# A change to a kernel

A Trainium2 kernel in Tile for eight cores. Each change is traced through the code before it is run; then its result is given, and at the end why.

## The inputs

From the reference program:

~~~python
D_MODEL = 1024
BATCH = 1
SEQ = 512
DEPTH = 2
HEAD_DIM = 64
ROPE_DIM = HEAD_DIM // 4
ROPE_THETA = 500000.0
Q_BLOCK = 128
LN_EPS = 1e-5
DIFF_HEADS = 4
NSA_HEADS = 8
NSA_KV_HEADS = 2
NSA_CMP_LEN = 32
NSA_CMP_STRIDE = 16
NSA_CMP_HIDDEN = 256
NSA_SEL_LEN = 64
NSA_TOPK = 8
NSA_WINDOW = 512
NSA_Q_BLOCK = 64
NSA_N_BRANCH = 3
NSA_BIG = 1e4
NEG = -1e30
FOX_HEADS = D_MODEL // HEAD_DIM
FOX_WIDTH = FOX_HEADS * HEAD_DIM
D_FF = 4 * D_MODEL
ALPHA = (2 * DEPTH) ** 0.25
BETA = (8 * DEPTH) ** -0.25
N_EVEN = (DEPTH + 1) // 2
N_ODD = DEPTH // 2
DIFF_QK = DIFF_HEADS * 2 * HEAD_DIM
DIFF_V = DIFF_HEADS * 2 * HEAD_DIM
NSA_Q = NSA_HEADS * HEAD_DIM
NSA_KV = NSA_KV_HEADS * HEAD_DIM
EVEN_SPLITS = (DIFF_QK, DIFF_QK, DIFF_V, NSA_Q, NSA_KV, NSA_KV, NSA_KV, NSA_KV, NSA_KV, NSA_KV, NSA_HEADS * NSA_N_BRANCH)
EVEN_COLS = sum(EVEN_SPLITS)
EVEN_MIX = DIFF_V + NSA_Q
ODD_SPLITS = (FOX_WIDTH, FOX_WIDTH, FOX_WIDTH, FOX_HEADS)
ODD_COLS = sum(ODD_SPLITS)
def setup_float32(seed: int = 0) -> dict:
    key = jax.random.key(0)
    ks = jax.random.split(key, 16)
    def nrm(k, shape, scale):
        return jax.random.normal(k, shape, jnp.float32) * scale
    return {
        'x': nrm(ks[0], (BATCH, SEQ, D_MODEL), 1.0),
        'ln_gain': 1.0 + nrm(ks[1], (DEPTH, 2, D_MODEL), 0.02),
        'ln_bias': nrm(ks[2], (DEPTH, 2, D_MODEL), 0.02),
        'mlp_w_up': nrm(ks[3], (DEPTH, D_MODEL, D_FF), D_MODEL ** -0.5),
        'mlp_w_down': nrm(ks[4], (DEPTH, D_FF, D_MODEL), BETA * D_FF ** -0.5),
        'w_in_even': nrm(ks[5], (N_EVEN, D_MODEL, EVEN_COLS), D_MODEL ** -0.5),
        'w_out_even': nrm(ks[6], (N_EVEN, EVEN_MIX, D_MODEL), BETA * EVEN_MIX ** -0.5),
        'diff_lambda': nrm(ks[7], (N_EVEN, 4, HEAD_DIM), 0.1),
        'diff_subln': 1.0 + nrm(ks[8], (N_EVEN, 2 * HEAD_DIM), 0.02),
        'nsa_pe': nrm(ks[9], (N_EVEN, 2, NSA_CMP_LEN, HEAD_DIM), 0.1),
        'nsa_cmp_w1': nrm(ks[10], (N_EVEN, 2, NSA_CMP_LEN * HEAD_DIM, NSA_CMP_HIDDEN), (NSA_CMP_LEN * HEAD_DIM) ** -0.5),
        'nsa_cmp_b1': nrm(ks[11], (N_EVEN, 2, NSA_CMP_HIDDEN), 0.02),
        'nsa_cmp_w2': nrm(ks[12], (N_EVEN, 2, NSA_CMP_HIDDEN, HEAD_DIM), NSA_CMP_HIDDEN ** -0.5),
        'w_in_odd': nrm(ks[13], (N_ODD, D_MODEL, ODD_COLS), D_MODEL ** -0.5),
        'fox_f_bias': jnp.linspace(1.0, 6.0, FOX_HEADS, dtype=jnp.float32)[None, :] + nrm(ks[14], (N_ODD, FOX_HEADS), 0.1),
        'w_out_odd': nrm(ks[15], (N_ODD, FOX_WIDTH, D_MODEL), BETA * FOX_WIDTH ** -0.5),
    }
def setup_float32(seed=0):
    import zlib
    import numpy as np
    out = dict(_drawn_inputs(seed))
    spreads = {}
    factors = {'diff_subln': 24.001, 'nsa_pe': 31.159, 'nsa_cmp_b1': 54.095, 'nsa_cmp_w1': 2.972}
    for name, (base, spread) in spreads.items():
        noise = np.random.default_rng([zlib.crc32(name.encode()), seed]).standard_normal(out[name].shape)
        drawn = base * np.exp(spread * noise) if base else spread * noise
        out[name] = __import__('jax').numpy.asarray(drawn.astype(out[name].dtype))
    for name, factor in factors.items():
        out[name] = (out[name] * factor).astype(out[name].dtype)
    return out
def setup_inputs():
    return {k: jnp.asarray(v).astype(jnp.bfloat16) for k, v in setup_float32(0).items()}
~~~

## The kernel

This version passes the check below. Parts that the changes do not touch are left out, as marked.

~~~python
import numpy as np
import ml_dtypes
from concourse import mybir
import concourse.bass as bass
BF = mybir.dt.bfloat16
F32 = mybir.dt.float32
AF = mybir.ActivationFunctionType
OP = mybir.AluOpType
AX = mybir.AxisListType
RG = [list(range(8))]
ALPHA = 4.0 ** 0.25
EPS = 1e-5
LAM_INIT = 0.2
NEG = -1e30
def input_shard_spec():
    m = ("core_a", "core_b", "hbm")
    return {
        "mlp_w_up": (None, None, m),
        "mlp_w_down": (None, m, None),
        "w_out_odd": (None, m, None),
    }
def _consts():
    c = {}
    i128 = np.arange(128)
    ident = np.eye(128)
# ... lines 26 to 37 left out
    for h in range(2):
        for s in range(3):
            selh[s * 2 + h, h, :] = 1.0
    c["cb"] = np.concatenate([ident, causal, idstack128, bdmask, ones, cm.reshape(128, 128), selh.reshape(128, 256)], 1).astype(ml_dtypes.bfloat16)
    tri = (i128[:, None] <= i128[None, :]).astype(np.float32)
    blk8 = ((i128[:, None] // 8) == (i128[None, :] // 8)).astype(np.float32)
    inv = 500000.0 ** (-np.arange(8, dtype=np.float32) / 8)
    perm = np.zeros((128, 128), np.float32)
    for g in range(2):
        for d in range(8):
# ... lines 48 to 78 left out
        st = np.zeros((128, 256))
# ... lines 80 to 101 left out
def kernel(tc, ins, outs):
    nc = tc.nc
    V, S, G, T, D = nc.vector, nc.scalar, nc.gpsimd, nc.tensor, nc.sync
# ... lines 105 to 111 left out
    from contextlib import ExitStack
    es = ExitStack()
    pool = es.enter_context(tc.sbuf_pool(name="per", bufs=1))
    wk = es.enter_context(tc.sbuf_pool(name="wk", bufs=2))
    pmm = es.enter_context(tc.psum_pool(name="pmm", bufs=4))
    ppt = es.enter_context(tc.psum_pool(name="ppt", bufs=2))
    pac = es.enter_context(tc.psum_pool(name="pac", bufs=2))
    uid = [0]
    def per(shape, dt, name):
        return pool.tile(shape, dt, name=name)
    def wt(shape, dt, tag, bufs=2):
        uid[0] += 1
        return wk.tile(shape, dt, name=f"{tag}_{uid[0]}", tag=tag, bufs=bufs)
    def mmt(shape=(128, 512), dt=F32):
        uid[0] += 1
        return pmm.tile(list(shape), dt, name=f"mm{uid[0]}", tag="mm", padded_shape=None)
    def ptt(shape=(128, 512), dt=F32):
        uid[0] += 1
        return ppt.tile(list(shape), dt, name=f"pt{uid[0]}", tag="pt")
    def act_(shape=(128, 512), dt=F32):
        uid[0] += 1
        return pac.tile(list(shape), dt, name=f"ac{uid[0]}", tag="ac")
    def mm(o, l, r, start=True, stop=True, **kw):
        T.matmul(o, l, r, start=start, stop=stop, **kw)
    def xchg(dst, src, stream, **kw):
        with tc.collective(replica_groups=RG, shared_outs=[dst], sems=1, stream=stream) as cc:
            inc = cc.remote_dma_broadcast_einops(dst, src, remote_sem=cc.sems[0], **kw)
            cc.wait_inc(cc.sems[0], inc, acquire=[dst])
    def dma(out, in_, after=None):
        i = D.dma_start(out=out, in_=in_)
        if after is not None:
            tc.add_manual_dep(i.ins, after.ins.name, mybir.DependencyInfo(mybir.DependencyClass.Sync, mybir.DependencyReason.DATA), reason="pace loads")
        return i
    cb = per([128, 960], BF, "cb")
    dma(out=cb[:, 0:128], in_=dcb[:, 0:128])
    xr = per([128, 4, 1024], BF, "xr")
    for b in range(4):
        dma(out=xr[:, b, :], in_=ins["x"][0, 128 * b:128 * b + 128, :])
# ... lines 150 to 152 left out
    def wcol(w, off, n):
        return w[:, bass.ds(off, n)].rearrange("(j p) c -> p j c", p=128)
# ... lines 155 to 157 left out
    dma(out=wp1[:, :, 256:320], in_=wcol(we, pid * 64 + 1536, 64))
    dma(out=wp1[:, :, 320:384], in_=wcol(we, pid * 64 + 2304, 64))
    pf = per([128, 260], F32, "pf")
    dma(out=pf[:], in_=dpf[bass.ds(pid, 1), :, :].rearrange("o p f -> (o p) f"))
    dma(out=wp2[:, :, 128:192], in_=wcol(we, dh * 64 + 2048, 64))
    dma(out=wp2[:, :, 192:195], in_=wcol(we, pid * 3 + 2816, 3))
    dma(out=wp1[:, :, 0:128], in_=wcol(we, dh * 128, 128))
    dma(out=wp1[:, :, 128:256], in_=wcol(we, dh * 128 + 512, 128))
    pb = per([128, 512], BF, "pb")
    dma(out=pb[:], in_=dpb[bass.ds(pid, 1), :, :].rearrange("o p f -> (o p) f"))
    dma(out=cb[:, 128:960], in_=dcb[:, 128:960])
# ... lines 169 to 172 left out
    dma(out=per_[:], in_=ins["nsa_pe"][0][bass.ds(kv, 1)].rearrange("o (m i) d -> (o m) (i d)", i=2))
    b1 = per([128, 1], BF, "b1")
    dma(out=b1[:], in_=ins["nsa_cmp_b1"][0][bass.ds(kv, 1), bass.ds(hh * 128, 128)].rearrange("o h -> h o"))
    w2 = per([128, 64], BF, "w2")
    dma(out=w2[:], in_=ins["nsa_cmp_w2"][0][bass.ds(kv, 1), bass.ds(hh * 128, 128), :].rearrange("o h d -> (o h) d"))
    for q in range(4):
        dma(out=w1[:, 4 * q:4 * q + 4, :], in_=w1v[:, 4 * q:4 * q + 4, :])
    dma(out=wp2[:, :, 0:128], in_=wcol(we, dh * 128 + 1024, 128))
    cf = per([128, 710], F32, "cf")
    dma(out=cf[:, 384:582], in_=dcf[:, 384:582])
    lamr = per([128, 4, 64], BF, "lamr")
    dma(out=lamr[:], in_=ins["diff_lambda"][0].rearrange("a b -> (a b)").partition_broadcast(128).rearrange("p (a b) -> p a b", a=4))
    subl = per([128, 1], BF, "subl")
    dma(out=subl[:], in_=ins["diff_subln"][0].rearrange("(d o) -> d o", o=1))
    lnr = per([64, 128], BF, "lnr")
    dma(out=lnr[0:32, :], in_=ins["ln_gain"].rearrange("l i (j p) -> (l i j) p", p=128))
    dma(out=lnr[32:64, :], in_=ins["ln_bias"].rearrange("l i (j p) -> (l i j) p", p=128))
# ... lines 190 to 192 left out
    for l in range(2):
        wup.append(per([128, 8, 512], BF, f"wup{l}"))
        wdn.append(per([128, 4, 1024], BF, f"wdn{l}"))
    def load_out0(after):
        dma(out=wod[:], in_=ins["w_out_even"][0][bass.ds(dh * 128, 128), :], after=after)
        for g in range(2):
            dma(out=won[64 * g:64 * g + 64, :], in_=ins["w_out_even"][0][bass.ds(pid * 64 + 512, 64), :], after=after)
    def load_up(l, after):
        u = ins["mlp_w_up"][l].rearrange("(j p) f -> p j f", p=128)
        for q in range(4):
            dma(out=wup[l][:, 2 * q:2 * q + 2, :], in_=u[:, 2 * q:2 * q + 2, :], after=after)
    def load_dn(l, after):
        d = ins["mlp_w_down"][l].rearrange("(k p) f -> p k f", p=128)
        for q in range(4):
            dma(out=wdn[l][:, q, :], in_=d[:, q, :], after=after)
    wo_ = ins["w_in_odd"][0]
    wq1 = per([128, 8, 128], BF, "wq1")
    wk1 = per([128, 8, 128], BF, "wk1")
    wv1 = per([128, 8, 130], BF, "wv1")
    fbr = per([128, 2], BF, "fbr")
    wo1 = per([128, 1024], BF, "wo1")
    g2r = per([128, 128], BF, "g2r")
    b2r = per([128, 128], BF, "b2r")
    def load_l1(after):
        dma(out=wq1[:], in_=wcol(wo_, pid * 128, 128), after=after)
        dma(out=wk1[:], in_=wcol(wo_, pid * 128 + 1024, 128), after=after)
        dma(out=wv1[:, :, 0:128], in_=wcol(wo_, pid * 128 + 2048, 128), after=after)
        dma(out=wv1[:, :, 128:130], in_=wcol(wo_, pid * 2 + 3072, 2), after=after)
        dma(out=fbr[:], in_=ins["fox_f_bias"][0][bass.ds(pid * 2, 2)].partition_broadcast(128), after=after)
        dma(out=cf[:, 0:384], in_=dcf[:, 0:384], after=after)
        dma(out=cf[:, 582:710], in_=dcf[:, 582:710], after=after)
        dma(out=wo1[:], in_=ins["w_out_odd"][0], after=after)
        for t_, nm in ((g2r, "ln_gain"), (b2r, "ln_bias")):
            dma(out=t_[:], in_=ins[nm][1, 1].rearrange("(b c) -> b c", c=128).partition_broadcast(16), after=after)
    ident = cb[:, 0:128]
    causal = cb[:, 128:256]
    idstack = cb[:, 256:320]
# ... lines 230 to 235 left out
    tri = cf[:, 0:128]
    onesf = cf[:, 128:256]
    blk8 = cf[:, 256:384]
# ... lines 239 to 243 left out
    identf = cf[:, 582:710]
# ... lines 245 to 268 left out
    KT = per([128, 2, 512], BF, "KT")
# ... lines 270 to 277 left out
    G.memset(hT_[:], 0.0)
    def proj(p, w, c0, n, b0, nb):
        for b in range(b0, b0 + nb):
            for j in range(8):
                mm(p[:, b - b0], xT[:, j, 128 * b:128 * b + 128], w[:, j, c0:c0 + n], start=(j == 0), stop=(j == 7), skip_group_check=True)
    def rope(dst, src, ct, st, shp):
        rt = wt(shp, F32, "rt")
        rs = wt(shp, F32, "rs")
# ... lines 286 to 289 left out
    def l0_B():
        p = mmt((128, 4, 2, 64))
        proj(p[:].rearrange("p b h d -> p b (h d)"), wp1, 256, 128, 0, 4)
        S.copy(qB[:], p[:])
        rope(qB, p[:], ctabs, stabs, [128, 4, 2, 16])
# ... lines 295 to 302 left out
        for b0 in (0, 2):
# ... lines 304 to 308 left out
    def l0_C():
        p = mmt((128, 4, 128))
        proj(p[:], wp2, 0, 128, 0, 4)
        S.copy(dV[:], p[:])
    def l0_xB():
        p = ptt((128, 4, 128))
        for b in range(4):
            for g in range(2):
                mm(p[64 * g:64 * g + 64, b, :], qB[:, b, 0, :], ident, skip_group_check=True)
        V.tensor_scalar(nQT[:], p[:], gmk8, None, OP.mult)
# ... lines 319 to 334 left out
    def l0_kvx():
        xchg(kvall[:], qB[:, :, 1, :], "s0", repeat="R p b f -> S p b R f")
    def l0_kT():
        for br in range(2):
            p = ptt((128, 4, 128), BF)
            for b in range(4):
                T.transpose(p[:, b, :], kvall[:, b, 4 * br:4 * br + 2, :].rearrange("p r f -> p (r f)"), ident)
            (S.copy if br else V.tensor_copy)(KT[:, br, :], p[:].rearrange("p b q -> p (b q)"))
    def l0_cmp():
# ... lines 344 to 356 left out
        S.activation(u, u, AF.Exp, scale=-2.0 * 0.7978845608028654)
# ... lines 358 to 363 left out
        xchg(ccall[:], csend[:], "s1", repeat="R p f -> S p R f")
    def l0_cmp2():
        sm = wt([128, 2, 32], F32, "csm")
        V.tensor_reduce(sm[:], ccall[:].rearrange("p (k r) n -> p k n r", k=2), AX.X, OP.add)
        p = ptt((128, 32))
        mm(p[:], perm, sm[:, 0, :])
        a = wt([128, 32], F32, "ca")
        V.tensor_tensor(a[:], p[:], skc, OP.mult)
        b_ = wt([128, 32], F32, "cb_")
        V.tensor_tensor(b_[:], sm[:, 0], ckc, OP.mult)
        V.tensor_tensor(kcT[:], a[:], b_[:], OP.add)
        V.tensor_copy(vcT[:, 0:31], sm[:, 1, 0:31])
        p3 = ptt((32, 128), BF)
        T.transpose(p3[:], vcT[:], ident)
        V.tensor_copy(vc[0:32, :], p3[:])
    def softmax(ps, n, tag, nrow=128):
        nm = wt([128, 1], F32, "nm", 4)
        V.tensor_reduce(nm[:], ps, AX.X, OP.max, negate=True)
        P = wt([128, 512], BF, tag, 3)
        sm = wt([128, 1], F32, "sm", 4)
        S.activation(P[:, 0:n], ps, AF.Exp, bias=nm[:], accum_out=sm[:])
        return P, sm
    oDT = [per([128, 256], BF, f"oDT{h}") for h in range(2)]
    oNT = [per([128, 256], BF, f"oNT{h}") for h in range(2)]
    od = [per([128, 128], BF, f"od{h}") for h in range(2)]
    def l0_diff(h):
        po = act_((128, 128))
        for t in range(2):
            b = 2 * h + t
            n = 128 * (b + 1)
            ps = mmt()
            mm(ps[:, 0:n], Qbd[:, b, :], dKT[:, 0:n], stop=False)
            mm(ps[:, n - 128:n], ident, maskd, start=False)
            P, sm = softmax(ps[:, 0:n], n, "P")
            w = wt([128, 1], F32, "w", 4)
            V.reciprocal(w[:], sm[:])
            dg = wt([128, 64], BF, "dgd")
            V.tensor_scalar(dg[:], idstack, w[:], lamv[:], OP.mult, OP.mult)
            pt = ptt((128, 4, 64))
            for k in range(b + 1):
                mm(pt[:, k, :], P[:, 128 * k:128 * k + 128], dg[:])
            pts = wt([128, 4, 64], BF, "ptd")
            V.tensor_copy(pts[:, 0:b + 1, :], pt[:, 0:b + 1, :])
            for k in range(b + 1):
                mm(po[64 * t:64 * t + 64, :], pts[:, k, :], dV[:, k, :], start=(k == 0), stop=(k == b), skip_group_check=True)
        sq = wt([128, 128], F32, "dsq")
        ss = wt([128, 1], F32, "dss")
        S.activation(sq[:], po[:], AF.Square, accum_out=ss[:])
        lg = wt([128, 1], F32, "dlg")
        S.activation(lg[:], ss[:], AF.Ln, scale=1.0 / 128, bias=epst[:])
        S.activation(lg[:], lg[:], AF.Exp, scale=-0.5)
        V.tensor_scalar(od[h][:], po[:], lg[:], None, OP.mult)
        pt = ptt((128, 256))
        mm(pt[:], od[h][:], selt)
        V.tensor_scalar(oDT[h][:], pt[:], subc[:], None, OP.mult)
    def l0_nsa(h):
        po = act_((128, 2, 128))
        pend = []
        for t in range(2):
            b = 2 * h + t
            n = 128 * (b + 1)
            e1 = egate[:, b, :]
            for br in range(2):
                ps = mmt()
                mm(ps[:, 0:n], nQT[:, b, :], KT[:, br, 0:n], stop=False)
                mm(ps[:, n - 128:n], ident, causal, start=False)
                P, sm = softmax(ps[:, 0:n], n, "P")
                w = wt([128, 1], F32, "w", 4)
                V.tensor_tensor(w[:], sm[:], e1[:, 1 + br:2 + br], OP.mult)
                V.reciprocal(w[:], w[:])
                dg = wt([128, 128], BF, "dg", 3)
                V.tensor_scalar(dg[:], ident, w[:], None, OP.mult)
                pt = ptt((128, 4, 128))
                for k in range(b + 1):
                    mm(pt[:, k, :], P[:, 128 * k:128 * k + 128], dg[:])
                pts = wt([128, 4, 128], BF, "pts", 3)
                if br == 0:
                    V.tensor_copy(pts[:, 0:b + 1, :], pt[:, 0:b + 1, :])
                else:
                    S.copy(pts[:, 0:b + 1, :], pt[:, 0:b + 1, :])
                for k in range(b + 1):
                    mm(po[:, t, :], kvall[:, k, 4 * br + 2:4 * br + 4, :].rearrange("p r f -> p (r f)"), pts[:, k, :],
                       start=(br == 0 and k == 0), stop=False, skip_group_check=True)
            ps = mmt((128, 32))
            mm(ps[:], nQT[:, b, :], kcT[:], stop=False)
            mm(ps[:], ident, cmask[:, b, :], start=False)
            nm = wt([128, 1], F32, "nm", 4)
            V.tensor_reduce(nm[:], ps[:], AX.X, OP.max, negate=True)
            Pc = wt([128, 128], BF, "Pc")
            G.memset(Pc[:], 0.0)
            sm = wt([128, 1], F32, "sm", 4)
            S.activation(Pc[:, 0:32], ps[:], AF.Exp, bias=nm[:], accum_out=sm[:])
            w = wt([128, 1], F32, "w", 4)
            V.tensor_tensor(w[:], sm[:], e1[:, 0:1], OP.mult)
            V.reciprocal(w[:], w[:])
            dg = wt([128, 128], BF, "dg", 3)
            V.tensor_scalar(dg[:], ident, w[:], rv[:, b:b + 1], OP.mult, OP.mult)
            pt = ptt((128, 128))
            mm(pt[:], Pc[:], dg[:])
            pts = wt([128, 128], BF, "ptc")
            V.tensor_copy(pts[:], pt[:])
            mm(po[:, t, :], vc[:], pts[:], start=False, stop=True, skip_group_check=True)
        LAST["nsa"] = V.tensor_copy(oNT[h][:], po[:].rearrange("p t q -> p (t q)"))
    LAST = {}
    send = {}
    recv = {}
    def evac_send(sd, j0, ps, eng):
        o = sd[:].rearrange("p s (k a) -> p k s a", a=16)[:, 2 * j0:2 * j0 + 4, :, :]
        i = ps.rearrange("p j (t s a) -> p (j t) s a", t=2, s=8)
        if eng == 0:
            V.tensor_copy(o, i)
        else:
            S.copy(o, i)
    def out_proj(l, h):
        sd = wt([128, 8, 256], BF, "sd", 2)
        rc = wt([128, 8, 256], BF, "rc", 2)
        for jj in range(4):
            ps = mmt((128, 2, 256))
            for i in range(2):
                j = 2 * jj + i
                js = slice(128 * j, 128 * j + 128)
                if l == 0:
                    mm(ps[:, i, :], wonm[:, js], oNT[h][:], stop=False, skip_group_check=True)
                    mm(ps[:, i, :], wod[:, js], oDT[h][:], start=False, skip_group_check=True)
                else:
                    mm(ps[:, i, :], wo1[:, js], oFT[h][:], skip_group_check=True)
            evac_send(sd, 2 * jj, ps[:], jj % 2)
        xchg(rc[:], sd[:], f"s{h}", rearrange="R p S f -> S p R f")
        recv[("o", l, h)] = rc
    def ln_stage(l, i, h, rc, resin, name):
        pz = act_((128, 256))
        for r in range(8):
            mm(pz[:], ident, rc[:, r, :], start=(r == 0), stop=(r == 7))
        z = wt([128, 8, 32], F32, "z")
        V.scalar_tensor_tensor(z[:].rearrange("p j u -> p (j u)"), resin[:].rearrange("p j t a -> p (j t a)"), ALPHA, pz[:], OP.mult, OP.add)
        zs = wt([128, 8, 2, 32], BF, "zs")
        S.activation(zs[:, :, 1, :], z[:], AF.Square)
        G.tensor_copy(zs[:, :, 0, :], z[:])
        pst = ptt((128, 64))
        for j in range(8):
            mm(pst[:], ones_b, zs[:, j].rearrange("p k u -> p (k u)"), start=(j == 0), stop=(j == 7))
        mu = wt([128, 32], F32, "mu")
        V.tensor_scalar(mu[:], pst[:, 0:32], 1.0 / 1024, None, OP.mult)
        m2 = wt([128, 32], F32, "m2")
        V.tensor_tensor(m2[:], mu[:], mu[:], OP.mult)
        V.scalar_tensor_tensor(m2[:], pst[:, 32:64], 1.0 / 1024, m2[:], OP.mult, OP.subtract)
        V.tensor_scalar(m2[:], m2[:], 0.0, None, OP.max)
        S.activation(m2[:], m2[:], AF.Ln, bias=epst[:])
        S.activation(m2[:], m2[:], AF.Exp, scale=-0.5)
        V.tensor_tensor(z[:], z[:], mu[:].unsqueeze(1).to_broadcast([128, 8, 32]), OP.subtract)
        V.tensor_tensor(z[:], z[:], m2[:].unsqueeze(1).to_broadcast([128, 8, 32]), OP.mult)
        o = (l * 2 + i) * 8
        V.tensor_tensor(z[:], z[:], lnc[:, o:o + 8].unsqueeze(2).to_broadcast([128, 8, 32]), OP.mult)
        xn = per([128, 8, 2, 16], F32, f"xn{name}")
        V.tensor_tensor(xn[:].rearrange("p j t a -> p j (t a)"), z[:], lnc[:, 32 + o:40 + o].unsqueeze(2).to_broadcast([128, 8, 32]), OP.add)
        xb = per([128, 256], BF, f"xb{name}")
        S.copy(xb[:], xn[:].rearrange("p j t a -> p (j t a)"))
        xg = wt([128, 8, 256], BF, "xg", 3)
        xchg(xg[:], xb[:], f"s{h}", repeat="R p f -> S p R f")
        return xn, xg
    def xg_rhs(xg, j):
        return xg[:].rearrange("p r (j t a) -> p j t r a", j=8, t=2)[:, j]
    def xg_lhs(xg, j, t):
        return xg[:].rearrange("p r (j t a) -> p j t r a", j=8, t=2)[:, j, t]
    def mlp_up(l, h, xg):
        hT = wt([128, 4, 256], BF, "hT", 2)
        for fp in range(2):
            ps = mmt((128, 2, 256))
            for i in range(2):
                f = 2 * fp + i
                for j in range(8):
                    mm(ps[:, i, :].rearrange("p (t r a) -> p t r a", t=2, r=8), wup[l][:, j, 128 * f:128 * f + 128], xg_rhs(xg, j), start=(j == 0), stop=(j == 7), skip_group_check=True)
            rl = wt([128, 2, 256], BF, "rl")
            S.activation(rl[:], ps[:], AF.Relu)
            LAST["up"] = V.tensor_tensor(hT[:, 2 * fp:2 * fp + 2, :], rl[:], rl[:], OP.mult)
        return hT
    def mlp_down(l, h, hT):
        sd = wt([128, 8, 256], BF, "sd", 2)
        rc = wt([128, 8, 256], BF, "rc", 2)
        for jj in range(4):
            ps = mmt((128, 2, 256))
            for i in range(2):
                j = 2 * jj + i
                for f in range(4):
                    mm(ps[:, i, :], wdn[l][:, f, 128 * j:128 * j + 128], hT[:, f, :], start=(f == 0), stop=(f == 3), skip_group_check=True)
            evac_send(sd, 2 * jj, ps[:], jj % 2)
        xchg(rc[:], sd[:], f"s{h}", rearrange="R p S f -> S p R f")
        return rc
# ... lines 552 to 567 left out
    onet = per([128, 1], F32, "onet")
# ... lines 569 to 578 left out
    lnc = per([128, 64], F32, "lnc")
    V.tensor_copy(lnc[:], lnp[:])
    res = [per([128, 8, 2, 16], F32, f"res0_{h}") for h in range(2)]
# ... lines 582 to 600 left out
    V.tensor_scalar(wonm[:], won[:], gmk, None, OP.mult)
    x1, x2 = [None, None], [None, None]
    load_up(0, None)
    load_dn(0, None)
    l0_diff(0)
    l0_diff(1)
    l0_kT()
    l0_cmp2()
    l0_nsa(0)
    out_proj(0, 0)
    x1[0], g0 = ln_stage(0, 0, 0, recv[("o", 0, 0)], res[0], "a0")
    l0_nsa(1)
    load_l1(LAST["nsa"])
    out_proj(0, 1)
    x1[1], g1 = ln_stage(0, 0, 1, recv[("o", 0, 1)], res[1], "a1")
    h0 = mlp_up(0, 0, g0)
    load_up(1, LAST["up"])
    load_dn(1, LAST["up"])
    r0 = mlp_down(0, 0, h0)
    x2[0], f0 = ln_stage(0, 1, 0, r0, x1[0], "b0")
    h1 = mlp_up(0, 1, g1)
    r1 = mlp_down(0, 1, h1)
    x2[1], f1 = ln_stage(0, 1, 1, r1, x1[1], "b1")
    QF = per([128, 2, 512], BF, "QF")
    KF = per([128, 512], BF, "KF")
    VF = per([128, 4, 128], BF, "VF")
    lf = per([128, 4, 2], F32, "lf")
    negT = per([128, 512], BF, "negT")
    G.memset(QF[:], 0.0)
    G.memset(negT[:], 0.0)
    oFT = [per([128, 256], BF, f"oFT{h}") for h in range(2)]
    fb = per([128, 2], F32, "fb")
    V.tensor_copy(fb[:], fbr[:])
    def fox_qkv(h, xg):
        hs = slice(256 * h, 256 * h + 256)
        pq = mmt((128, 256))
        for j in range(8):
            mm(pq[:].rearrange("p (t r a) -> p t r a", t=2, r=8), wq1[:, j, :], xg_rhs(xg, j), start=(j == 0), stop=(j == 7))
        S.mul(QF[0:64, 0, hs], pq[0:64, :], 0.125)
        S.mul(QF[64:128, 1, hs], pq[64:128, :], 0.125)
        pk = mmt((128, 256))
        for j in range(8):
            mm(pk[:].rearrange("p (t r a) -> p t r a", t=2, r=8), wk1[:, j, :], xg_rhs(xg, j), start=(j == 0), stop=(j == 7))
        V.tensor_copy(KF[:, hs], pk[:])
        pv = mmt((128, 256))
        for j in range(8):
            mm(pv[:].rearrange("p (t r a) -> p t r a", t=2, r=8), wv1[:, j, 0:128], xg_rhs(xg, j), start=(j == 0), stop=(j == 7))
        vT = wt([128, 256], BF, "vT")
        S.copy(vT[:], pv[:])
        pf_ = mmt((2, 256))
        for j in range(8):
            mm(pf_[:].rearrange("p (t r a) -> p t r a", t=2, r=8), wv1[:, j, 128:130], xg_rhs(xg, j), start=(j == 0), stop=(j == 7))
        zT = wt([2, 256], F32, "zT")
        V.tensor_copy(zT[:], pf_[:])
        for t in range(2):
            b = 2 * h + t
            pvt = ptt((128, 128), BF)
            T.transpose(pvt[:], vT[:, 128 * t:128 * t + 128], ident)
            pz = ptt((128, 2))
            T.transpose(pz[:], zT[:, 128 * t:128 * t + 128], identf[0:2, 0:2])
            z = wt([128, 2], F32, "fz")
            V.tensor_tensor(z[:], pz[:], fb[:], OP.add)
            V.tensor_copy(VF[:, b, :], pvt[:])
            n = wt([128, 2], F32, "fn")
            V.tensor_scalar(n[:], z[:], -1.0, None, OP.mult)
            V.tensor_tensor(n[:], n[:], z[:], OP.min)
            S.activation(n[:], n[:], AF.Exp)
            S.activation(n[:], n[:], AF.Ln, bias=onet[:])
            V.scalar_tensor_tensor(lf[:, b, :], z[:], 0.0, n[:], OP.min, OP.subtract)
            pc = ptt((128, 2))
            for k in range(b):
                mm(pc[:], onesf, lf[:, k, :], start=(k == 0), stop=False)
            mm(pc[:], tri, lf[:, b, :], start=(b == 0), stop=True)
            ng = wt([128, 2], F32, "fng")
            V.tensor_scalar(ng[:], pc[:], -1.0, None, OP.mult)
            sp = wt([128, 3, 2], BF, "fsp")
            V.tensor_copy(sp[:, 0, :], ng[:])
            V.tensor_tensor(ng[:], ng[:], sp[:, 0, :], OP.subtract)
            V.tensor_copy(sp[:, 1, :], ng[:])
            V.tensor_tensor(sp[:, 2, :], ng[:], sp[:, 1, :], OP.subtract)
            pn = ptt((6, 128), BF)
            T.transpose(pn[:], sp[:].rearrange("p a b -> p (a b)"), ident)
            V.tensor_copy(negT[0:6, 128 * b:128 * b + 128], pn[:])
    def fox_attn(h):
        po = act_((128, 2, 128))
        for t in range(2):
            b = 2 * h + t
            n = 128 * (b + 1)
            for hd in range(2):
                ps = mmt()
                mm(ps[:, 0:n], QF[:, hd, 128 * b:128 * b + 128], KF[:, 0:n], stop=False)
                mm(ps[:, 0:n], cb[:, 704 + 128 * hd - 0:704 + 128 * hd + 128], negT[:, 0:n], start=False, stop=False)
                mm(ps[:, n - 128:n], ident, causal, start=False)
                P, sm = softmax(ps[:, 0:n], n, "P")
                w = wt([128, 1], F32, "w", 4)
                V.reciprocal(w[:], sm[:])
                dg = wt([128, 128], BF, "dg", 3)
                V.tensor_scalar(dg[:], ident, w[:], None, OP.mult)
                pt = ptt((128, 4, 128))
                for k in range(b + 1):
                    mm(pt[:, k, :], P[:, 128 * k:128 * k + 128], dg[:])
                pts = wt([128, 4, 128], BF, "pts", 3)
                if hd == 0:
                    V.tensor_copy(pts[:, 0:b + 1, :], pt[:, 0:b + 1, :])
                else:
                    S.copy(pts[:, 0:b + 1, :], pt[:, 0:b + 1, :])
                for k in range(b + 1):
                    mm(po[64 * hd:64 * hd + 64, t, :], VF[:, k, 64 * hd:64 * hd + 64], pts[:, k, :], start=(k == 0), stop=(k == b), skip_group_check=True)
        S.copy(oFT[h][:], po[:].rearrange("p t q -> p (t q)"))
    x3 = [None, None]
    def mlp_down_row(h, hT):
        rcs = []
        for t in range(2):
            sd = wt([128, 1024], BF, "sf", 2)
            for dd in range(2):
                ps = mmt()
                for f in range(4):
                    mm(ps[:], hT[:, f, 128 * t:128 * t + 128], wdn[1][:, f, 512 * dd:512 * dd + 512], start=(f == 0), stop=(f == 3))
                if dd:
                    S.copy(sd[:, 512 * dd:512 * dd + 512], ps[:])
                else:
                    V.tensor_copy(sd[:, 512 * dd:512 * dd + 512], ps[:])
            rc = per([128, 8, 128], BF, f"rf{h}_{t}")
            xchg(rc[:], sd[:], f"s{h}", rearrange="R (S a) (b c) -> S (a b) R c", sizes=dict(a=16, c=128))
            rcs.append(rc)
        return rcs
    def final_ln(h, rcs):
        rt = per([128, 2, 128], F32, f"frt{h}")
        pr = act_((128, 2, 128))
        xo = per([128, 2, 16, 8], F32, f"xo{h}")
        for t in range(2):
            G.tensor_copy(xo[:, t].rearrange("p a j -> p j a"), x3[h][:, :, t, :])
            T.transpose(pr[:, t, :], xo[:, t].rearrange("p a j -> p (a j)"), identf)
        S.mul(rt[:], pr[:], ALPHA)
        pz = act_((128, 2, 128))
        for t in range(2):
            for r in range(8):
                mm(pz[:, t, :], ident, rcs[t][:, r, :], start=(r == 0), stop=(r == 7), skip_group_check=True)
        z = per([128, 2, 128], F32, f"fz{h}")
        st = per([128, 4], F32, f"fst{h}")
        sq = per([128, 2, 128], F32, f"fsq{h}")
        for t in range(2):
            V.scalar_tensor_tensor(z[:, t, :], pz[:, t, :], 1.0, rt[:, t, :], OP.mult, OP.add, accum_out=st[:, t:t + 1])
            S.activation(sq[:, t, :], z[:, t, :], AF.Square, accum_out=st[:, 2 + t:3 + t])
        pst = ptt((128, 4))
        mm(pst[:], blk8, st[:])
        mu = per([128, 2], F32, f"fmu{h}")
        V.tensor_scalar(mu[:], pst[:, 0:2], 1.0 / 1024, None, OP.mult)
        m2 = per([128, 2], F32, f"fm2{h}")
        V.tensor_tensor(m2[:], mu[:], mu[:], OP.mult)
        V.scalar_tensor_tensor(m2[:], pst[:, 2:4], 1.0 / 1024, m2[:], OP.mult, OP.subtract)
        V.tensor_scalar(m2[:], m2[:], 0.0, None, OP.max)
        S.activation(m2[:], m2[:], AF.Ln, bias=epst[:])
        S.activation(m2[:], m2[:], AF.Exp, scale=-0.5)
        for t in range(2):
            V.tensor_scalar(z[:, t, :], z[:, t, :], mu[:, t:t + 1], m2[:, t:t + 1], OP.subtract, OP.mult)
        V.tensor_tensor(z[:], z[:], g2r[:].unsqueeze(1).to_broadcast([128, 2, 128]), OP.mult)
        ob = per([128, 256], BF, f"fob{h}")
        V.tensor_tensor(ob[:].rearrange("p (t c) -> p t c", t=2), z[:], b2r[:].unsqueeze(1).to_broadcast([128, 2, 128]), OP.add)
        fin = per([128, 8, 2, 128], BF, f"fin{h}")
        xchg(fin[:], ob[:].rearrange("p (t c) -> p t c", t=2), f"s{h}", repeat="R p t c -> S p R t c")
        ov = out.rearrange("o s d -> (o s d)").rearrange("(h t r p c) -> h t p r c", h=2, t=2, r=8, p=128)
        for t in range(2):
            (D if t == 0 else S).dma_start(out=ov[h, t], in_=fin[:, :, t, :])
    fox_qkv(0, f0)
    fox_attn(0)
    out_proj(1, 0)
    x3[0], g0 = ln_stage(1, 0, 0, recv[("o", 1, 0)], x2[0], "c0")
    fox_qkv(1, f1)
    fox_attn(1)
    out_proj(1, 1)
    x3[1], g1 = ln_stage(1, 0, 1, recv[("o", 1, 1)], x2[1], "c1")
    h0 = mlp_up(1, 0, g0)
    r0 = mlp_down_row(0, h0)
    final_ln(0, r0)
    h1 = mlp_up(1, 1, g1)
    r1 = mlp_down_row(1, h1)
    final_ln(1, r1)
    es.close()
~~~

## The check

Each version is built for the chip and then run in the instruction-level simulator with its race detector on. The run must end, and the outputs must be finite and agree with the reference within bounds. A version can fail by a data race, a semaphore race, a deadlock, NaN or inf, wrong values, a read of memory that it has not written, or a refusal by the build. The simulator fills memory that was never written with NaN and refuses most reads of bytes that still belong to an earlier tile. Tile gives a tile its slot at its first write; tiles of one tag take their slots in the order in which the code first writes them, while other ready work may be reordered; a deadlock over slots is found when the kernel is built.

## Change 1, to the kernel above

~~~diff
--- before.py
+++ after.py
@@ -40,7 +40,7 @@
             selh[s * 2 + h, h, :] = 1.0
     c["cb"] = np.concatenate([ident, causal, idstack128, bdmask, ones, cm.reshape(128, 128), selh.reshape(128, 256)], 1).astype(ml_dtypes.bfloat16)
     tri = (i128[:, None] <= i128[None, :]).astype(np.float32)
-    blk8 = ((i128[:, None] // 8) == (i128[None, :] // 8)).astype(np.float32)
+    blk8 = ((i128[:, None] // 4) == (i128[None, :] // 4)).astype(np.float32)
     inv = 500000.0 ** (-np.arange(8, dtype=np.float32) / 8)
     perm = np.zeros((128, 128), np.float32)
     for g in range(2):
@@ -113,7 +113,8 @@
     es = ExitStack()
     pool = es.enter_context(tc.sbuf_pool(name="per", bufs=1))
     wk = es.enter_context(tc.sbuf_pool(name="wk", bufs=2))
-    pmm = es.enter_context(tc.psum_pool(name="pmm", bufs=4))
+    pmm = es.enter_context(tc.psum_pool(name="pmm", bufs=3))
+    pzz = es.enter_context(tc.psum_pool(name="pzz", bufs=1))
     ppt = es.enter_context(tc.psum_pool(name="ppt", bufs=2))
     pac = es.enter_context(tc.psum_pool(name="pac", bufs=2))
     uid = [0]
@@ -131,6 +132,9 @@
     def act_(shape=(128, 512), dt=F32):
         uid[0] += 1
         return pac.tile(list(shape), dt, name=f"ac{uid[0]}", tag="ac")
+    def zt_(shape=(128, 512), dt=F32):
+        uid[0] += 1
+        return pzz.tile(list(shape), dt, name=f"zz{uid[0]}", tag="zz")
     def mm(o, l, r, start=True, stop=True, **kw):
         T.matmul(o, l, r, start=start, stop=stop, **kw)
     def xchg(dst, src, stream, **kw):
@@ -211,8 +215,8 @@
     wv1 = per([128, 8, 130], BF, "wv1")
     fbr = per([128, 2], BF, "fbr")
     wo1 = per([128, 1024], BF, "wo1")
-    g2r = per([128, 128], BF, "g2r")
-    b2r = per([128, 128], BF, "b2r")
+    g2r = per([128, 256], BF, "g2r")
+    b2r = per([128, 256], BF, "b2r")
     def load_l1(after):
         dma(out=wq1[:], in_=wcol(wo_, pid * 128, 128), after=after)
         dma(out=wk1[:], in_=wcol(wo_, pid * 128 + 1024, 128), after=after)
@@ -223,7 +227,7 @@
         dma(out=cf[:, 582:710], in_=dcf[:, 582:710], after=after)
         dma(out=wo1[:], in_=ins["w_out_odd"][0], after=after)
         for t_, nm in ((g2r, "ln_gain"), (b2r, "ln_bias")):
-            dma(out=t_[:], in_=ins[nm][1, 1].rearrange("(b c) -> b c", c=128).partition_broadcast(16), after=after)
+            dma(out=t_[:], in_=ins[nm][1, 1].rearrange("(b c) -> b c", c=256).partition_broadcast(32), after=after)
     ident = cb[:, 0:128]
     causal = cb[:, 128:256]
     idstack = cb[:, 256:320]
@@ -377,10 +381,10 @@
         T.transpose(p3[:], vcT[:], ident)
         V.tensor_copy(vc[0:32, :], p3[:])
     def softmax(ps, n, tag, nrow=128):
-        nm = wt([128, 1], F32, "nm", 4)
+        nm = wt([128, 1], F32, "nm", 8)
         V.tensor_reduce(nm[:], ps, AX.X, OP.max, negate=True)
-        P = wt([128, 512], BF, tag, 3)
-        sm = wt([128, 1], F32, "sm", 4)
+        P = wt([128, 512], BF, tag, 4)
+        sm = wt([128, 1], F32, "sm", 8)
         S.activation(P[:, 0:n], ps, AF.Exp, bias=nm[:], accum_out=sm[:])
         return P, sm
     oDT = [per([128, 256], BF, f"oDT{h}") for h in range(2)]
@@ -395,7 +399,7 @@
             mm(ps[:, 0:n], Qbd[:, b, :], dKT[:, 0:n], stop=False)
             mm(ps[:, n - 128:n], ident, maskd, start=False)
             P, sm = softmax(ps[:, 0:n], n, "P")
-            w = wt([128, 1], F32, "w", 4)
+            w = wt([128, 1], F32, "w", 8)
             V.reciprocal(w[:], sm[:])
             dg = wt([128, 64], BF, "dgd")
             V.tensor_scalar(dg[:], idstack, w[:], lamv[:], OP.mult, OP.mult)
@@ -428,15 +432,14 @@
                 mm(ps[:, 0:n], nQT[:, b, :], KT[:, br, 0:n], stop=False)
                 mm(ps[:, n - 128:n], ident, causal, start=False)
                 P, sm = softmax(ps[:, 0:n], n, "P")
-                w = wt([128, 1], F32, "w", 4)
+                w = wt([128, 1], F32, "w", 8)
                 V.tensor_tensor(w[:], sm[:], e1[:, 1 + br:2 + br], OP.mult)
                 V.reciprocal(w[:], w[:])
-                dg = wt([128, 128], BF, "dg", 3)
-                V.tensor_scalar(dg[:], ident, w[:], None, OP.mult)
-                pt = ptt((128, 4, 128))
+                V.tensor_scalar(P[:, 0:n], P[:, 0:n], w[:], None, OP.mult)
+                pt = ptt((128, 4, 128), BF)
                 for k in range(b + 1):
-                    mm(pt[:, k, :], P[:, 128 * k:128 * k + 128], dg[:])
-                pts = wt([128, 4, 128], BF, "pts", 3)
+                    T.transpose(pt[:, k, :], P[:, 128 * k:128 * k + 128], ident)
+                pts = wt([128, 4, 128], BF, "pts", 4)
                 if br == 0:
                     V.tensor_copy(pts[:, 0:b + 1, :], pt[:, 0:b + 1, :])
                 else:
@@ -447,13 +450,13 @@
             ps = mmt((128, 32))
             mm(ps[:], nQT[:, b, :], kcT[:], stop=False)
             mm(ps[:], ident, cmask[:, b, :], start=False)
-            nm = wt([128, 1], F32, "nm", 4)
+            nm = wt([128, 1], F32, "nm", 8)
             V.tensor_reduce(nm[:], ps[:], AX.X, OP.max, negate=True)
             Pc = wt([128, 128], BF, "Pc")
             G.memset(Pc[:], 0.0)
-            sm = wt([128, 1], F32, "sm", 4)
+            sm = wt([128, 1], F32, "sm", 8)
             S.activation(Pc[:, 0:32], ps[:], AF.Exp, bias=nm[:], accum_out=sm[:])
-            w = wt([128, 1], F32, "w", 4)
+            w = wt([128, 1], F32, "w", 8)
             V.tensor_tensor(w[:], sm[:], e1[:, 0:1], OP.mult)
             V.reciprocal(w[:], w[:])
             dg = wt([128, 128], BF, "dg", 3)
@@ -476,7 +479,7 @@
             S.copy(o, i)
     def out_proj(l, h):
         sd = wt([128, 8, 256], BF, "sd", 2)
-        rc = wt([128, 8, 256], BF, "rc", 2)
+        rc = wt([128, 8, 256], BF, "rc", 3)
         for jj in range(4):
             ps = mmt((128, 2, 256))
             for i in range(2):
@@ -491,7 +494,7 @@
         xchg(rc[:], sd[:], f"s{h}", rearrange="R p S f -> S p R f")
         recv[("o", l, h)] = rc
     def ln_stage(l, i, h, rc, resin, name):
-        pz = act_((128, 256))
+        pz = zt_((128, 256))
         for r in range(8):
             mm(pz[:], ident, rc[:, r, :], start=(r == 0), stop=(r == 7))
         z = wt([128, 8, 32], F32, "z")
@@ -514,10 +517,11 @@
         V.tensor_tensor(z[:], z[:], m2[:].unsqueeze(1).to_broadcast([128, 8, 32]), OP.mult)
         o = (l * 2 + i) * 8
         V.tensor_tensor(z[:], z[:], lnc[:, o:o + 8].unsqueeze(2).to_broadcast([128, 8, 32]), OP.mult)
+        xb = wt([128, 256], BF, "xb")
+        bb = lnc[:, 32 + o:40 + o].unsqueeze(2).to_broadcast([128, 8, 32])
+        V.tensor_tensor(xb[:].rearrange("p (j u) -> p j u", j=8), z[:], bb, OP.add)
         xn = per([128, 8, 2, 16], F32, f"xn{name}")
-        V.tensor_tensor(xn[:].rearrange("p j t a -> p j (t a)"), z[:], lnc[:, 32 + o:40 + o].unsqueeze(2).to_broadcast([128, 8, 32]), OP.add)
-        xb = per([128, 256], BF, f"xb{name}")
-        S.copy(xb[:], xn[:].rearrange("p j t a -> p (j t a)"))
+        G.tensor_tensor(xn[:].rearrange("p j t a -> p j (t a)"), z[:], bb, OP.add)
         xg = wt([128, 8, 256], BF, "xg", 3)
         xchg(xg[:], xb[:], f"s{h}", repeat="R p f -> S p R f")
         return xn, xg
@@ -539,7 +543,7 @@
         return hT
     def mlp_down(l, h, hT):
         sd = wt([128, 8, 256], BF, "sd", 2)
-        rc = wt([128, 8, 256], BF, "rc", 2)
+        rc = wt([128, 8, 256], BF, "rc", 3)
         for jj in range(4):
             ps = mmt((128, 2, 256))
             for i in range(2):
@@ -602,29 +606,11 @@
     x1, x2 = [None, None], [None, None]
     load_up(0, None)
     load_dn(0, None)
-    l0_diff(0)
-    l0_diff(1)
-    l0_kT()
-    l0_cmp2()
-    l0_nsa(0)
-    out_proj(0, 0)
-    x1[0], g0 = ln_stage(0, 0, 0, recv[("o", 0, 0)], res[0], "a0")
-    l0_nsa(1)
-    load_l1(LAST["nsa"])
-    out_proj(0, 1)
-    x1[1], g1 = ln_stage(0, 0, 1, recv[("o", 0, 1)], res[1], "a1")
-    h0 = mlp_up(0, 0, g0)
-    load_up(1, LAST["up"])
-    load_dn(1, LAST["up"])
-    r0 = mlp_down(0, 0, h0)
-    x2[0], f0 = ln_stage(0, 1, 0, r0, x1[0], "b0")
-    h1 = mlp_up(0, 1, g1)
-    r1 = mlp_down(0, 1, h1)
-    x2[1], f1 = ln_stage(0, 1, 1, r1, x1[1], "b1")
     QF = per([128, 2, 512], BF, "QF")
     KF = per([128, 512], BF, "KF")
     VF = per([128, 4, 128], BF, "VF")
     lf = per([128, 4, 2], F32, "lf")
+    lfs = per([128, 2], F32, "lfs")
     negT = per([128, 512], BF, "negT")
     G.memset(QF[:], 0.0)
     G.memset(negT[:], 0.0)
@@ -633,54 +619,58 @@
     V.tensor_copy(fb[:], fbr[:])
     def fox_qkv(h, xg):
         hs = slice(256 * h, 256 * h + 256)
+        v4 = lambda p: p[:].rearrange("p (t r a) -> p t r a", t=2, r=8)
+        pf_ = mmt((2, 256))
+        for j in range(8):
+            mm(v4(pf_), wv1[:, j, 128:130], xg_rhs(xg, j), start=(j == 0), stop=(j == 7))
+        zT = wt([2, 256], F32, "zT")
+        V.tensor_copy(zT[:], pf_[:])
+        pz = ptt((128, 2, 2))
+        for t in range(2):
+            T.transpose(pz[:, t, :], zT[:, 128 * t:128 * t + 128], identf[0:2, 0:2])
+        z = wt([128, 2, 2], F32, "fz")
+        V.tensor_tensor(z[:], pz[:], fb[:].unsqueeze(1).to_broadcast([128, 2, 2]), OP.add)
+        n = wt([128, 2, 2], F32, "fn")
+        V.scalar_tensor_tensor(n[:], z[:], -1.0, z[:], OP.mult, OP.min)
+        S.activation(n[:], n[:], AF.Exp)
+        S.activation(n[:], n[:], AF.Ln, bias=onet[:])
+        lfh = lf[:, 2 * h:2 * h + 2, :]
+        V.scalar_tensor_tensor(lfh, z[:], 0.0, n[:], OP.min, OP.subtract)
+        pc = ptt((128, 2, 2))
+        mm(pc[:], tri, lfh, stop=False, skip_group_check=True)
+        mm(pc[:, 1, :], onesf, lfh[:, 0, :], start=False, stop=(h == 0), skip_group_check=True)
+        if h == 1:
+            mm(pc[:], onesf, lfs[:].unsqueeze(1).to_broadcast([128, 2, 2]), start=False, skip_group_check=True)
+        sp = wt([128, 2, 3, 2], BF, "fsp")
+        r1 = wt([128, 2, 2], F32, "fr1")
+        V.tensor_scalar(sp[:, :, 0, :], pc[:], -1.0, None, OP.mult)
+        V.scalar_tensor_tensor(r1[:], pc[:], -1.0, sp[:, :, 0, :], OP.mult, OP.subtract)
+        V.tensor_copy(sp[:, :, 1, :], r1[:])
+        V.tensor_tensor(sp[:, :, 2, :], r1[:], sp[:, :, 1, :], OP.subtract)
+        if h == 0:
+            G.tensor_tensor(lfs[:], lf[:, 0, :], lf[:, 1, :], OP.add)
         pq = mmt((128, 256))
         for j in range(8):
-            mm(pq[:].rearrange("p (t r a) -> p t r a", t=2, r=8), wq1[:, j, :], xg_rhs(xg, j), start=(j == 0), stop=(j == 7))
+            mm(v4(pq), wq1[:, j, :], xg_rhs(xg, j), start=(j == 0), stop=(j == 7))
         S.mul(QF[0:64, 0, hs], pq[0:64, :], 0.125)
         S.mul(QF[64:128, 1, hs], pq[64:128, :], 0.125)
         pk = mmt((128, 256))
         for j in range(8):
-            mm(pk[:].rearrange("p (t r a) -> p t r a", t=2, r=8), wk1[:, j, :], xg_rhs(xg, j), start=(j == 0), stop=(j == 7))
+            mm(v4(pk), wk1[:, j, :], xg_rhs(xg, j), start=(j == 0), stop=(j == 7))
         V.tensor_copy(KF[:, hs], pk[:])
+        pn = ptt((6, 2, 128), BF)
+        for t in range(2):
+            T.transpose(pn[:, t, :], sp[:, t].rearrange("p a b -> p (a b)"), ident)
+        V.tensor_copy(negT[0:6, hs], pn[:].rearrange("p t q -> p (t q)"))
         pv = mmt((128, 256))
         for j in range(8):
-            mm(pv[:].rearrange("p (t r a) -> p t r a", t=2, r=8), wv1[:, j, 0:128], xg_rhs(xg, j), start=(j == 0), stop=(j == 7))
+            mm(v4(pv), wv1[:, j, 0:128], xg_rhs(xg, j), start=(j == 0), stop=(j == 7))
         vT = wt([128, 256], BF, "vT")
         S.copy(vT[:], pv[:])
-        pf_ = mmt((2, 256))
-        for j in range(8):
-            mm(pf_[:].rearrange("p (t r a) -> p t r a", t=2, r=8), wv1[:, j, 128:130], xg_rhs(xg, j), start=(j == 0), stop=(j == 7))
-        zT = wt([2, 256], F32, "zT")
-        V.tensor_copy(zT[:], pf_[:])
+        pvt = ptt((128, 2, 128), BF)
         for t in range(2):
-            b = 2 * h + t
-            pvt = ptt((128, 128), BF)
-            T.transpose(pvt[:], vT[:, 128 * t:128 * t + 128], ident)
-            pz = ptt((128, 2))
-            T.transpose(pz[:], zT[:, 128 * t:128 * t + 128], identf[0:2, 0:2])
-            z = wt([128, 2], F32, "fz")
-            V.tensor_tensor(z[:], pz[:], fb[:], OP.add)
-            V.tensor_copy(VF[:, b, :], pvt[:])
-            n = wt([128, 2], F32, "fn")
-            V.tensor_scalar(n[:], z[:], -1.0, None, OP.mult)
-            V.tensor_tensor(n[:], n[:], z[:], OP.min)
-            S.activation(n[:], n[:], AF.Exp)
-            S.activation(n[:], n[:], AF.Ln, bias=onet[:])
-            V.scalar_tensor_tensor(lf[:, b, :], z[:], 0.0, n[:], OP.min, OP.subtract)
-            pc = ptt((128, 2))
-            for k in range(b):
-                mm(pc[:], onesf, lf[:, k, :], start=(k == 0), stop=False)
-            mm(pc[:], tri, lf[:, b, :], start=(b == 0), stop=True)
-            ng = wt([128, 2], F32, "fng")
-            V.tensor_scalar(ng[:], pc[:], -1.0, None, OP.mult)
-            sp = wt([128, 3, 2], BF, "fsp")
-            V.tensor_copy(sp[:, 0, :], ng[:])
-            V.tensor_tensor(ng[:], ng[:], sp[:, 0, :], OP.subtract)
-            V.tensor_copy(sp[:, 1, :], ng[:])
-            V.tensor_tensor(sp[:, 2, :], ng[:], sp[:, 1, :], OP.subtract)
-            pn = ptt((6, 128), BF)
-            T.transpose(pn[:], sp[:].rearrange("p a b -> p (a b)"), ident)
-            V.tensor_copy(negT[0:6, 128 * b:128 * b + 128], pn[:])
+            T.transpose(pvt[:, t, :], vT[:, 128 * t:128 * t + 128], ident)
+        V.tensor_copy(VF[:, 2 * h:2 * h + 2, :], pvt[:])
     def fox_attn(h):
         po = act_((128, 2, 128))
         for t in range(2):
@@ -692,14 +682,13 @@
                 mm(ps[:, 0:n], cb[:, 704 + 128 * hd - 0:704 + 128 * hd + 128], negT[:, 0:n], start=False, stop=False)
                 mm(ps[:, n - 128:n], ident, causal, start=False)
                 P, sm = softmax(ps[:, 0:n], n, "P")
-                w = wt([128, 1], F32, "w", 4)
+                w = wt([128, 1], F32, "w", 8)
                 V.reciprocal(w[:], sm[:])
-                dg = wt([128, 128], BF, "dg", 3)
-                V.tensor_scalar(dg[:], ident, w[:], None, OP.mult)
-                pt = ptt((128, 4, 128))
+                V.tensor_scalar(P[:, 0:n], P[:, 0:n], w[:], None, OP.mult)
+                pt = ptt((128, 4, 128), BF)
                 for k in range(b + 1):
-                    mm(pt[:, k, :], P[:, 128 * k:128 * k + 128], dg[:])
-                pts = wt([128, 4, 128], BF, "pts", 3)
+                    T.transpose(pt[:, k, :], P[:, 128 * k:128 * k + 128], ident)
+                pts = wt([128, 4, 128], BF, "pts", 4)
                 if hd == 0:
                     V.tensor_copy(pts[:, 0:b + 1, :], pt[:, 0:b + 1, :])
                 else:
@@ -709,7 +698,7 @@
         S.copy(oFT[h][:], po[:].rearrange("p t q -> p (t q)"))
     x3 = [None, None]
     def mlp_down_row(h, hT):
-        rcs = []
+        rc = wt([128, 8, 256], BF, "rc", 3)
         for t in range(2):
             sd = wt([128, 1024], BF, "sf", 2)
             for dd in range(2):
@@ -720,59 +709,75 @@
                     S.copy(sd[:, 512 * dd:512 * dd + 512], ps[:])
                 else:
                     V.tensor_copy(sd[:, 512 * dd:512 * dd + 512], ps[:])
-            rc = per([128, 8, 128], BF, f"rf{h}_{t}")
-            xchg(rc[:], sd[:], f"s{h}", rearrange="R (S a) (b c) -> S (a b) R c", sizes=dict(a=16, c=128))
-            rcs.append(rc)
-        return rcs
-    def final_ln(h, rcs):
-        rt = per([128, 2, 128], F32, f"frt{h}")
+            xchg(rc[64 * t:64 * t + 64], sd[:], f"s{h}", rearrange="R (S a) (b c) -> S (a b) R c", sizes=dict(a=16, c=256))
+        return rc
+    def final_ln(h, rc):
+        rt = per([128, 256], F32, f"frt{h}")
+        xo = per([128, 2, 2, 16, 4], F32, f"xo{h}")
         pr = act_((128, 2, 128))
-        xo = per([128, 2, 16, 8], F32, f"xo{h}")
-        for t in range(2):
-            G.tensor_copy(xo[:, t].rearrange("p a j -> p j a"), x3[h][:, :, t, :])
-            T.transpose(pr[:, t, :], xo[:, t].rearrange("p a j -> p (a j)"), identf)
-        S.mul(rt[:], pr[:], ALPHA)
-        pz = act_((128, 2, 128))
-        for t in range(2):
-            for r in range(8):
-                mm(pz[:, t, :], ident, rcs[t][:, r, :], start=(r == 0), stop=(r == 7), skip_group_check=True)
-        z = per([128, 2, 128], F32, f"fz{h}")
-        st = per([128, 4], F32, f"fst{h}")
-        sq = per([128, 2, 128], F32, f"fsq{h}")
-        for t in range(2):
-            V.scalar_tensor_tensor(z[:, t, :], pz[:, t, :], 1.0, rt[:, t, :], OP.mult, OP.add, accum_out=st[:, t:t + 1])
-            S.activation(sq[:, t, :], z[:, t, :], AF.Square, accum_out=st[:, 2 + t:3 + t])
-        pst = ptt((128, 4))
+        x3v = x3[h][:].rearrange("p (b u) t a -> p u t a b", u=2)
+        for u in range(2):
+            for t in range(2):
+                G.tensor_copy(xo[:, u, t], x3v[:, u, t])
+            T.transpose(pr[:, u, :], xo[:, u].rearrange("p t a b -> p (t a b)"), identf)
+        S.mul(rt[:], pr[:].rearrange("p u c -> p (u c)"), ALPHA)
+        pz = zt_((128, 256))
+        for r in range(8):
+            mm(pz[:], ident, rc[:, r, :], start=(r == 0), stop=(r == 7), skip_group_check=True)
+        z = per([128, 256], F32, f"fz{h}")
+        st = per([128, 2], F32, f"fst{h}")
+        sq = per([128, 256], F32, f"fsq{h}")
+        V.scalar_tensor_tensor(z[:], pz[:], 1.0, rt[:], OP.mult, OP.add, accum_out=st[:, 0:1])
+        S.activation(sq[:], z[:], AF.Square, accum_out=st[:, 1:2])
+        pst = ptt((128, 2))
         mm(pst[:], blk8, st[:])
-        mu = per([128, 2], F32, f"fmu{h}")
-        V.tensor_scalar(mu[:], pst[:, 0:2], 1.0 / 1024, None, OP.mult)
-        m2 = per([128, 2], F32, f"fm2{h}")
+        mu = per([128, 1], F32, f"fmu{h}")
+        V.tensor_scalar(mu[:], pst[:, 0:1], 1.0 / 1024, None, OP.mult)
+        m2 = per([128, 1], F32, f"fm2{h}")
         V.tensor_tensor(m2[:], mu[:], mu[:], OP.mult)
-        V.scalar_tensor_tensor(m2[:], pst[:, 2:4], 1.0 / 1024, m2[:], OP.mult, OP.subtract)
+        V.scalar_tensor_tensor(m2[:], pst[:, 1:2], 1.0 / 1024, m2[:], OP.mult, OP.subtract)
         V.tensor_scalar(m2[:], m2[:], 0.0, None, OP.max)
         S.activation(m2[:], m2[:], AF.Ln, bias=epst[:])
         S.activation(m2[:], m2[:], AF.Exp, scale=-0.5)
+        V.tensor_scalar(z[:], z[:], mu[:], m2[:], OP.subtract, OP.mult)
+        V.tensor_tensor(z[:], z[:], g2r[:], OP.mult)
+        ob = per([128, 256], BF, f"fob{h}")
+        V.tensor_tensor(ob[:], z[:], b2r[:], OP.add)
+        fin = wt([128, 8, 256], BF, "xg", 3)
+        xchg(fin[:], ob[:], f"s{h}", repeat="R p c -> S p R c")
+        ov = out.rearrange("o s d -> (o s d)").rearrange("(h t r p c) -> h t p r c", h=2, t=2, r=8, p=64)
         for t in range(2):
-            V.tensor_scalar(z[:, t, :], z[:, t, :], mu[:, t:t + 1], m2[:, t:t + 1], OP.subtract, OP.mult)
-        V.tensor_tensor(z[:], z[:], g2r[:].unsqueeze(1).to_broadcast([128, 2, 128]), OP.mult)
-        ob = per([128, 256], BF, f"fob{h}")
-        V.tensor_tensor(ob[:].rearrange("p (t c) -> p t c", t=2), z[:], b2r[:].unsqueeze(1).to_broadcast([128, 2, 128]), OP.add)
-        fin = per([128, 8, 2, 128], BF, f"fin{h}")
-        xchg(fin[:], ob[:].rearrange("p (t c) -> p t c", t=2), f"s{h}", repeat="R p t c -> S p R t c")
-        ov = out.rearrange("o s d -> (o s d)").rearrange("(h t r p c) -> h t p r c", h=2, t=2, r=8, p=128)
-        for t in range(2):
-            (D if t == 0 else S).dma_start(out=ov[h, t], in_=fin[:, :, t, :])
+            (D if t == 0 else S).dma_start(out=ov[h, t], in_=fin[64 * t:64 * t + 64])
+    l0_diff(0)
+    l0_kT()
+    l0_cmp2()
+    l0_nsa(0)
+    out_proj(0, 0)
+    x1[0], g0 = ln_stage(0, 0, 0, recv[("o", 0, 0)], res[0], "a0")
+    h0 = mlp_up(0, 0, g0)
+    load_l1(LAST["nsa"])
+    r0 = mlp_down(0, 0, h0)
+    x2[0], f0 = ln_stage(0, 1, 0, r0, x1[0], "b0")
+    l0_diff(1)
+    l0_nsa(1)
+    out_proj(0, 1)
+    x1[1], g1 = ln_stage(0, 0, 1, recv[("o", 0, 1)], res[1], "a1")
+    load_up(1, LAST["up"])
+    load_dn(1, LAST["up"])
     fox_qkv(0, f0)
     fox_attn(0)
     out_proj(1, 0)
     x3[0], g0 = ln_stage(1, 0, 0, recv[("o", 1, 0)], x2[0], "c0")
+    h1 = mlp_up(0, 1, g1)
+    r1 = mlp_down(0, 1, h1)
+    x2[1], f1 = ln_stage(0, 1, 1, r1, x1[1], "b1")
+    h0 = mlp_up(1, 0, g0)
+    r0 = mlp_down_row(0, h0)
+    final_ln(0, r0)
     fox_qkv(1, f1)
     fox_attn(1)
     out_proj(1, 1)
     x3[1], g1 = ln_stage(1, 0, 1, recv[("o", 1, 1)], x2[1], "c1")
-    h0 = mlp_up(1, 0, g0)
-    r0 = mlp_down_row(0, h0)
-    final_ln(0, r0)
     h1 = mlp_up(1, 1, g1)
     r1 = mlp_down_row(1, h1)
     final_ln(1, r1)
~~~

### Trace

1. The diff, hunk by hunk.
 - `blk8`: groups of 4 instead of 8.
 - Pools: `pmm` goes from 4 to 3; new `pzz` with 1 buffer, tag `zz`, through `zt_`.
 - `g2r`, `b2r`: widened to 256 columns, with their DMA rearranges changed to match.
 - `softmax`, `l0_diff`, `l0_nsa`: `nm`, `sm`, `w` to 8 buffers; `P` and `pts` to 4. In `l0_nsa` the diagonal matmul becomes an in-place scale of `P` and `T.transpose` into a BF PSUM tile.
 - `rc` to 3 buffers; `pz` in `ln_stage` from `zt_`; `xb` becomes a rotating tile; `xn` is added on GpSimd.
 - The layer-0 call sequence is deleted from its place, and `lfs` is added.
 - `fox_qkv`: rewritten for two blocks at once. `fox_attn`: the same scale and transpose.
 - `mlp_down_row`, `final_ln`: one `rc`, 256-column rows, `fin` in tag `xg`.
 - The call sequence returns, reordered, after all definitions.

2. PSUM: 3 + 1 + 2 + 2 = 8 tiles of at most one bank, and a partition has 8 banks. `zt_((128, 256))` in F32 is 1024 bytes, within a bank. The total closes.

3. Is `blk8` in step with the new row layout? `rearrange="R (S a) (b c) -> S (a b) R c"` with a=16, c=256 gives b=4, so 64 partitions per t at `64 * t`. A token's row is 4 adjacent partitions, and groups never cross 64. `blk8` by 4 sums exactly those, and 4 × 256 = 1024 matches the divisor.

4. Do the residual columns agree? `"p (b u) t a -> p u t a b"` with u=2 has j = 2b+u. After the transpose, partition is (t a b) = 64t+4a+b and column is 128u+p, so the feature is 256b+128u+p. This equals `rc`'s feature 256b+c. `g2r` takes 4 rows of 256 repeated 32 times, so partition 4a+b gets row b. Output: 2·2·8·64·256 = 524288 = 512·1024. This closes.

5. Transposes of `P`: `P` and `ident` are BF and `pt` is BF, (128, 4, 128), 1024 bytes. The Trainium skill's PSUM page says a 2-byte transpose writes pairs as aligned words, each element correct for unit step and even runs; 128 columns starting at 256-byte multiples satisfy this. The scaled width is `n`, and only k ≤ b blocks are transposed and read. `V.tensor_scalar(P[:, 0:n], P[:, 0:n], ...)` follows the activation as a tracked dependence. In `fox_qkv`, `pn` is (6, 2, 128) BF, also even runs, and `pz[:, t, :]` is an fp32 transpose. These close.

6. Prefix sums in `fox_qkv`: `mm(pc[:], tri, lfh, stop=False...)` starts over 4 columns. `onesf` on `lfh[:, 0, :]` adds block 0 to column pair 1 without `start`, so it adds to set bits. At h=1, `lfs` (`lf` block 0 + 1) is added to both pairs. Block 2 then has 0+1 and block 3 has 0+1+2. No other start touches the bank between. `r1` = −pc − sp0 and the third term is its remainder, so the three-way split holds. At h=1, `lfs` was written at h=0. The local `r1` does not shadow the outer one harmfully, because `fox_qkv` is its own scope.

7. New orders of rotating tiles. `xg` first writes: a0, b0, a1, c0, b1, fin0, c1, fin1, with 3 slots.
 - c0 takes a0's slot, whose last reader `mlp_up(0, 0, g0)` precedes it.
 - b1 takes b0's, read last in `fox_qkv(0, f0)`.
 - fin0 takes a1's, read last in `mlp_up(0, 1, g1)`.
 - c1 takes c0's after `mlp_up(1, 0, g0)`; fin1 takes b1's after `fox_qkv(1, f1)`.
 
 `zz` has one buffer; each `pz` is read by one Vector instruction within the same stage before the next. No cycle appears.

8. GpSimd operands: `G.tensor_tensor(xn..., z[:], bb, OP.add)` uses `z`, `lnc` and `xn`, all SBUF. `G.tensor_tensor(lfs...)` uses SBUF only. No PSUM operand, so their memory spaces are legal. SBUF shrinks: the four `rf` tiles (2048 bytes each) and two `fin` (4096 each) go, against one more `rc` (4096) and about 1 KiB each for `P` and `pts`.

9. Moved calls: who writes what the unmoved lines read? Removing the sequence removed `load_l1(LAST["nsa"])` from ahead of the setup block. That block stayed: `fb = per([128, 2], F32, "fb")` and `V.tensor_copy(fb[:], fbr[:])`. Is `fbr` written by then? Its only printed write is `dma(out=fbr[:], in_=ins["fox_f_bias"]...)` inside `load_l1`, which is a function body executed only at its call. The call now comes after `h0 = mlp_up(0, 0, g0)`, far below the copy. In the old order the call preceded the copy; now the trace records read first, write later.

10. Could scheduling repair that? Dependences follow recorded order: the copy of `fbr` has no earlier writer, and the later DMA becomes a write after the read. The DMA also waits on `LAST["nsa"]`. A tile receives its slot at its first write, so at the copy `fbr` does not even hold one of its own. The hidden lines 552 to 567, 569 to 578 and 582 to 600 precede the copy, but nothing printed suggests a second load of `fbr`; the retained DMA in `load_l1` is the one seen. The two columns of `fb` would then enter `V.tensor_tensor(z[:], pz[:], fb[:]...)` as unwritten values.

11. Other `load_l1` products: `wq1`, `wk1`, `wv1`, `wo1`, `g2r`, `b2r` and `identf`, `tri`, `onesf`, `blk8` are read in `fox_qkv`, `out_proj(1, …)` and `final_ln`, all called after `load_l1`. The l0 stages use `cf` columns 384 to 582, loaded early. `load_up(1, LAST["up"])` and `load_dn(1, …)` precede `mlp_up(1, 0, g0)`. Only `fbr` is read early.

12. Weighing: layouts, banks, rotation and the prefix sums hold. The copy of `fbr` ahead of its load is certain on every schedule and comes before any consumer. The expected failure is a read of a never-written tile; NaN in the forget gate, or a refusal when the tile has no slot, are the less likely ways for the same fault to be named.

Verdict before the run: it reads memory that it has not written, or goes out of bounds (chance of passing: 4 in 100).

### Result

The version read memory that it had not written, or went out of bounds.

~~~text
concourse.bass_interp.WorkerFailure: Worker process crashed during simulation: 1 (exit code 1), 2 (exit code 1), 3 (exit code 1), 4 (exit code 1), 5 (exit code 1), 6 (exit code 1), 7 (exit code 1), 8 (exit code 1)
Worker 1 raised RuntimeError: Attempt to read data for sbuf tensor fbr_169 (id: 29) accessed memory that's uninitialized
(The other workers' errors are in this exception's `raised`, and on stderr.)
~~~

## Trying a fix

Step 9 of the trace found this fault. The message names `fbr_169`, the source of `V.tensor_copy(fb[:], fbr[:])`, as uninitialized SBUF, in Worker 1's error. The copy has to be recorded after `load_l1(LAST["nsa"])` and before `fox_qkv(0, f0)`.

~~~diff
--- before.py
+++ after.py
@@ -617,5 +617,4 @@
     oFT = [per([128, 256], BF, f"oFT{h}") for h in range(2)]
     fb = per([128, 2], F32, "fb")
-    V.tensor_copy(fb[:], fbr[:])
     def fox_qkv(h, xg):
         hs = slice(256 * h, 256 * h + 256)
@@ -765,4 +764,5 @@
     load_up(1, LAST["up"])
     load_dn(1, LAST["up"])
+    V.tensor_copy(fb[:], fbr[:])
     fox_qkv(0, f0)
     fox_attn(0)
~~~

The copy now follows the DMA that fills `fbr`, so Tile records a read after a write, and `fb` is filled before either `fox_qkv` reads it. No tile, count or byte is added. The manual dependence of `load_l1` is only on `l0_nsa(0)`, so the later copy closes no cycle. The remaining risk is a fault that the early stop hid: reordered exchanges, the half writes of `rc`, or the new PSUM tiles. The traced layouts and rotations hold, which makes a pass likely. Chance of passing: 82 in 100.

The patched version passed the check.

The pass confirms that `fb` gets its values once the copy is recorded after the load, and that no fault behind the early stop fails the check; the patched version was not run on a chip. The patch cures the fault and gives up no part of the change. The order it adds is the one the data needs. No other printed place reads a `load_l1` tile early. The reordered exchanges, half writes of `rc` and PSUM pools passed together, so no hunk is proven alone.

## Why change 1 failed

The deciding rule comes from the language's dependence tracking, which follows recorded order: a read waits only for writes recorded before it, and a function body is recorded when it is called. Before the change, the call of `load_l1` stood above the copy, and that alone gave the copy a load to wait for.

A chip would be harmed too (not run): no wait makes the copy follow the load, so `fb` would take whatever SBUF held, and `V.tensor_tensor(z[:], pz[:], fb[:]...)` would carry it into the forget gates. The chip would likely raise no error.

The trace in hindsight. Step 9 decided it, by asking who writes `fbr` before the copy that stayed behind; step 10 showed that scheduling cannot reverse the recorded order.

One step's tally is incomplete, though its conclusion holds. Step 8's "the four `rf` tiles (2048 bytes each) and two `fin` (4096 each) go, against one more `rc` (4096) and about 1 KiB each for `P` and `pts`" omits smaller changes, among them that `g2r` and `b2r` gain 256 bytes each. SBUF still shrinks.

The first result settles the doubt over lines 552 to 567, 569 to 578 and 582 to 600: none fills `fbr` ahead of the copy. The pass of the patched version bears out steps 2 to 8 as far as the check reaches.

To carry over. When a block of calls is moved below other code, list every tile those calls write and check each read left above the new place, including one-line copies between function definitions.
